# A change to a kernel

A Trainium2 kernel in Tile. Each change is traced through the code before it is run; then its result is given, and at the end why.

## The reference

~~~python
import jax, jax.numpy as jnp
from jax import lax
import numpy as np
D_MODEL = 4096
BATCH = 1
SEQ = 256
DEPTH = 1
N_BRANCHES = 2
POOL_WIDTH = D_MODEL // 2
CONV_WIDTH = D_MODEL // 2
POOL_WINDOWS = (2, 4, 8, 16)
N_POOL_GROUPS = len(POOL_WINDOWS)
POOL_GROUP_DIM = POOL_WIDTH // N_POOL_GROUPS
CONV_K = 3
NORM_EPS = 1e-6
SPLIT_SIZES = (POOL_WIDTH, POOL_WIDTH, CONV_WIDTH, CONV_WIDTH, CONV_WIDTH, CONV_WIDTH,
               N_BRANCHES * D_MODEL)
PROJ_WIDTH = sum(SPLIT_SIZES)
SPLIT_POINTS = tuple(int(v) for v in np.cumsum(SPLIT_SIZES)[:-1])
kernel_name = "hybrid_pool_shortconv_gated_merge"
def rmsnorm(x, w):
    xf = x.astype(jnp.float32)
    y = xf * lax.rsqrt(jnp.mean(xf * xf, axis=-1, keepdims=True) + NORM_EPS)
    return (y * w.astype(jnp.float32)).astype(x.dtype)
def causal_multiscale_pool(u, pool_w, pool_scale):
    b, s, _ = u.shape
    ug = u.reshape(b, s, N_POOL_GROUPS, POOL_GROUP_DIM).astype(jnp.float32)
    cs = lax.cumsum(ug, axis=1)
    cs_pad = jnp.concatenate([jnp.zeros((b, 1, N_POOL_GROUPS, POOL_GROUP_DIM), jnp.float32), cs], axis=1)
    t1 = jnp.arange(1, s + 1, dtype=jnp.float32)
    pooled = []
    for g, w in enumerate(POOL_WINDOWS):
        upper = cs_pad[:, 1:, g]
        lower = jnp.concatenate([jnp.zeros((b, w - 1, POOL_GROUP_DIM), jnp.float32),
                                 cs_pad[:, : s + 1 - w, g]], axis=1)
        count = jnp.minimum(t1, jnp.float32(w))[None, :, None]
        pooled.append((upper - lower) / count - ug[:, :, g])
    pooled = jnp.stack(pooled, axis=2).astype(u.dtype)
    mixed = jnp.einsum('bsgc,gcd->bsgd', pooled, pool_w)
    return mixed.reshape(b, s, POOL_WIDTH) * pool_scale
def causal_gated_shortconv(u, b_gate, c_gate, conv_w, conv_b):
    s = u.shape[1]
    v = c_gate * u
    vpad = jnp.pad(v, ((0, 0), (CONV_K - 1, 0), (0, 0)))
    y = conv_b + sum(conv_w[k] * vpad[:, k:k + s] for k in range(CONV_K))
    return b_gate * y
def setup_inputs(seed: int = 0) -> dict:
    key = jax.random.key(seed)
    ks = jax.random.split(key, 11)
    d = D_MODEL
    x = jax.random.normal(ks[0], (BATCH, SEQ, d), jnp.float32)
    norm_w = 1.0 + 0.02 * jax.random.normal(ks[1], (DEPTH, d), jnp.float32)
    w_in = jax.random.normal(ks[2], (DEPTH, d, PROJ_WIDTH), jnp.float32) * d ** -0.5
    pool_w = jax.random.normal(ks[3], (DEPTH, N_POOL_GROUPS, POOL_GROUP_DIM, POOL_GROUP_DIM), jnp.float32) * POOL_GROUP_DIM ** -0.5
    pool_scale = 1.0 + 0.1 * jax.random.normal(ks[4], (DEPTH, POOL_WIDTH), jnp.float32)
    conv_w = jax.random.normal(ks[5], (DEPTH, CONV_K, CONV_WIDTH), jnp.float32) * CONV_K ** -0.5
    conv_b = 0.02 * jax.random.normal(ks[6], (DEPTH, CONV_WIDTH), jnp.float32)
    gate_b = 0.02 * jax.random.normal(ks[7], (DEPTH, N_BRANCHES, d), jnp.float32)
    w_branch = jax.random.normal(ks[8], (DEPTH, N_BRANCHES, POOL_WIDTH, d), jnp.float32) * POOL_WIDTH ** -0.5
    w_out = jax.random.normal(ks[9], (DEPTH, d, d), jnp.float32) * d ** -0.5
    final_norm_w = 1.0 + 0.02 * jax.random.normal(ks[10], (d,), jnp.float32)
    return {"x": x, "norm_w": norm_w, "w_in": w_in, "pool_w": pool_w,
            "pool_scale": pool_scale, "conv_w": conv_w, "conv_b": conv_b,
            "gate_b": gate_b, "w_branch": w_branch, "w_out": w_out,
            "final_norm_w": final_norm_w}
def reference(x, norm_w, w_in, pool_w, pool_scale, conv_w, conv_b, gate_b, w_branch, w_out, final_norm_w):
    b, s, d = x.shape
    for l in range(DEPTH):
        h = rmsnorm(x, norm_w[l])
        proj = jnp.einsum('bsd,de->bse', h, w_in[l])
        u_p, z_p, u_c, b_c, c_c, z_c, g_logit = jnp.split(proj, SPLIT_POINTS, axis=-1)
        y_pool = causal_multiscale_pool(u_p, pool_w[l], pool_scale[l]) * jax.nn.silu(z_p)
        y_conv = causal_gated_shortconv(u_c, b_c, c_c, conv_w[l], conv_b[l]) * jax.nn.silu(z_c)
        ys = jnp.stack([y_pool, y_conv], axis=2)
        br = jnp.einsum('bsnc,ncd->bsnd', ys, w_branch[l])
        gates = jax.nn.sigmoid(g_logit.reshape(b, s, N_BRANCHES, d) + gate_b[l])
        merged = jnp.sum(gates * br, axis=2)
        x = x + jnp.einsum('bsd,de->bse', merged, w_out[l])
    return rmsnorm(x, final_norm_w)
_drawn_inputs = setup_inputs
def setup_inputs(seed=0):
    import zlib
    import numpy as np
    out = dict(_drawn_inputs(seed))
    spreads = {}
    factors = {'norm_w': 3.857, 'conv_b': 40.237, 'gate_b': 8.0, 'final_norm_w': 8.125, 'pool_scale': 8.0}
    for name, (base, spread) in spreads.items():
        noise = np.random.default_rng([zlib.crc32(name.encode()), seed]).standard_normal(out[name].shape)
        drawn = base * np.exp(spread * noise) if base else spread * noise
        out[name] = __import__('jax').numpy.asarray(drawn.astype(out[name].dtype))
    for name, factor in factors.items():
        out[name] = (out[name] * factor).astype(out[name].dtype)
    return out
~~~

## The kernel

This version passes the check below. Parts that the changes do not touch are left out, as marked.

~~~python
from collections import deque
from contextlib import ExitStack
import concourse.bass as bass
import concourse.tile as tile
from concourse import mybir
from concourse.masks import make_identity
from concourse._compat import with_exitstack
F32 = mybir.dt.float32
F32R = mybir.dt.float32r
BF16 = mybir.dt.bfloat16
AF = mybir.ActivationFunctionType
ALU = mybir.AluOpType
P = 128
T = 256
D = 4096
HALF = D // 2
NU = 1024
NH = 512
EPS = 1e-6
WINDOWS = (2, 4, 8, 16)
KB = 256
NP_X, NS_X = 9, 7
NB = 1
NP_Y, NS_Y = 6, 2
RING = 60
NRAW = 3
AHEAD = 3
TICK = 6
WARM, WARM_1, WARM_2 = 10, 6, 0
DIRECT_LAST = (0, 1)
PACE = 5
TAIL = 3
@with_exitstack
def hybrid_block(ctx: ExitStack, tc: tile.TileContext, x, x_t, norm_t, w_in, pool_w, pool_scale,
                 conv_t, gate_b, w_branch, w_out, final_norm_w, out):
    nc = tc.nc
    xf, of = x[0], out[0]
    win, wbr, wout, pw = w_in, w_branch, w_out, pool_w
    pin = tc.keep_in_program_order
    def act(dst, src, func=AF.Copy, **kw):
        return pin(nc.scalar.activation(dst, src, func, **kw))
    def tt(dst, a, b, op):
        return pin(nc.vector.tensor_tensor(out=dst, in0=a, in1=b, op=op))
    def mul(dst, a, b):
        return tt(dst, a, b, ALU.mult)
    def add(dst, a, b):
        return tt(dst, a, b, ALU.add)
    def sub(dst, a, b):
        return tt(dst, a, b, ALU.subtract)
    def stt(dst, a, s, b, op0, op1, **kw):
        return pin(nc.vector.scalar_tensor_tensor(out=dst, in0=a, scalar=s, in1=b, op0=op0, op1=op1, **kw))
    def load(dst, src):
        return pin(nc.sync.dma_start(dst, src))
    def move(dst, src):
        return pin(nc.gpsimd.dma_start(dst, src))
    const = ctx.enter_context(tc.tile_pool(name="const", bufs=1))
    PSUM = bass.MemoryType.PSUM
    psum = ctx.enter_context(tc.tile_pool(name="psum", bufs=1, space=PSUM))
    dram = ctx.enter_context(tc.tile_pool(name="dram", bufs=1, space=bass.MemoryType.DRAM))
    def sb(name, shape, dt=F32):
        return const.tile(shape, dt, name=name)
    arena = sb("arena", [P, (4 * NP_X + 7 * NS_X + 2 * NB) * KB], F32R)
    ring = sb("ring", [P, RING * KB], F32R)
    raw = sb("raw", [P, NRAW, 2 * NU])
    R = sb("R", [P, 2, NU])
    E = sb("E", [P, 2, NU])
    Y = sb("Y", [P, 2, NU])
    V = sb("V", [P, 2, NH])
# ... lines 69 to 72 left out
    par_n = sb("par_n", [P, 32])
    par = sb("par", [P, 64])
    rin = sb("rin", [P, 2])
    rout = sb("rout", [P, 2])
    ossq = sb("ossq", [P, 2, 6])
    PE0 = psum.tile([P, 2, NH], F32, name="sums0")
    PE1 = [psum.tile([P, NH], F32, name=f"sums1{n}") for n in range(2)]
    PF = [psum.tile([P, NH], F32, name=f"shared{i}") for i in range(4)]
    gates_d = dram.tile([2, 4, P, 2, NU], F32, name="gates_d")
    y_d = dram.tile([2, 2, P, 4, 2, T], F32, name="y_d")
    m_d = dram.tile([4, P, 4, 2, T], F32, name="m_d")
    z_d = dram.tile([2, P, 2, NU], F32, name="z_d")
    o_d = dram.tile([3, P, 2, NU], F32, name="o_d")
    xrows = xf.rearrange("(t p) d -> p t d", p=P)
    xhome = (R, E, Y, R)
    def xc(a, b=None):
        q = flat(xhome[a // 4])[:, a % 4 * 2 * T:((b or a + 1) - 1) % 4 * 2 * T + 2 * T]
        return q if b else q.rearrange("p (k c) -> p k c", k=2)
    def load_x(a, b, queue=None):
        pin((queue or nc.sync).dma_start(xc(a, b), x_t[:, a:b].rearrange("p q k c -> p (q k c)")))
    def flat(q):
        return q.rearrange("p o c -> p (o c)")
    place = {}
    def replace_by(name):
        if place:
            place["stack"].close()
        place["stack"] = stack = ExitStack()
        ctx.enter_context(stack)
        return stack.enter_context(tc.tile_pool(name=name, bufs=1))
    op = replace_by("opening")
    diag, ones, std = (op.tile([P, P], F32, name=n) for n in ("diag", "ones", "std"))
    rbc = op.tile([P, T], F32, name="rbc")
    warm = V[:, 0, 0:P].bitcast(BF16)
    def p_slot(i):
        return arena[:, 4 * KB * i:4 * KB * (i + 1)].rearrange("p (a k t c) -> p a k t c", a=2, k=2, t=2)
    def s_slot(i):
        n = 9 if i < NB else 7
        o = (4 * NP_X + 7 * i + 2 * min(i, NB)) * KB
        return arena[:, o:o + n * KB].rearrange("p (a o c) -> p a o c", a=2, o=n)
    def sp_slot(i):
        o = (4 * NP_X + 7 * i + 2 * min(i, NB)) * KB
        return arena[:, o:o + 4 * KB].rearrange("p (a k t c) -> p a k t c", a=2, k=2, t=2)
    Q3, Q5, Q6, Q7, A12, A22, A11, A21 = range(8)
    class Operand:
        def __init__(self, kind, view, region):
            self.kind, self.view, self.region = kind, view, region
            self.ready = False
    busy = {}
    class Ring:
        def __init__(self, size):
            self.size, self.head, self.live = size, 0, []
        def alloc(self, n):
            at = self.head if self.head + n <= self.size else 0
            for a, m, _, _ in self.live:
                if at < a + m and a < at + n:
                    return None
            if at == 0 and self.head + n > self.size and any(a >= self.head for a, *_ in self.live):
                return None
            block = [at, n, 0, n]
            self.live.append(block)
            self.head = at + n
            return block
        def release(self, block, n):
            block[2] += n
            while self.live and self.live[0][2]:
                first = self.live[0]
                first[0] += first[2]
                first[1] -= first[2]
                first[2] = 0
                if first[1]:
                    break
                self.live.pop(0)
    rg = Ring(RING)
    def piece(block, off, n):
        o = (block[0] + off) * KB
        return ring[:, o:o + n * KB]
    class Step:
        def __init__(self, unit, kind, src=None, op=None, **kw):
            self.unit, self.kind, self.src, self.op = unit, kind, src, op
            self.__dict__.update(kw)
            self.raw = None
            self.ending = False
            self.pre, self.post, self.first = [], [], []
        def micros(self):
# ... lines 157 to 180 left out
                def sums(_):
                    add(tv, q[:, 0:1].to_broadcast([P, 2, NH]), q[:, 1:3])
                def direct(block):
                    self.bd = block
                    d = piece(block, 0, 12).rearrange("p (i a n) -> p i a n", i=3, a=2)
                    self.dh, self.dl = d[:, :, 0], d[:, :, 1]
                    act(self.dh, q[:, 1:4])
                    add(q[:, 0], tv[:, 0], q[:, 2])
                    sub(self.dl, q[:, 1:4], self.dh.bitcast(F32))
                    add(q[:, 1], q[:, 0], q[:, 3])
                def t13(block):
                    self.b13 = block
                    t = piece(block, 0, 8).rearrange("p (i a n) -> p i a n", i=2, a=2)
                    self.h13, self.l13 = t[:, :, 0], t[:, :, 1]
                    act(self.h13, tv)
                    sub(self.l13, tv, self.h13.bitcast(F32))
                def t24(block):
                    self.b24 = block
                    t = piece(block, 0, 8).rearrange("p (i a n) -> p i a n", i=2, a=2)
                    self.h24, self.l24 = t[:, :, 0], t[:, :, 1]
                    act(self.h24, q[:, 0:2])
                    sub(self.l24, q[:, 0:2], self.h24.bitcast(F32))
                return self.pre + self.post + [(0, None, sums), (12, None, direct), (8, None, t13), (8, None, t24)]
            if self.kind == "B":
                def parts(block):
                    self.block = block
                    self.h = piece(block, 0, 8).rearrange("p (t n) -> p t n", t=2)
                    self.l = piece(block, 8, 8).rearrange("p (t n) -> p t n", t=2)
                    act(self.h, R)
                    sub(self.l, R, self.h.bitcast(F32))
                return [(16, lambda: self.unit.flags.get("base"), parts)]
            if self.kind == "M":
                g = self.g
                e = E.rearrange("p a n -> p (a n)")[:, g * 1024:(g + 1) * 1024].rearrange(
                    "p (k t) -> p k t", k=4)
                def weights(block):
                    self.bw = block
                    self.h = piece(block, 0, 8).rearrange("p (k n) -> p k n", k=4)
                    self.l = piece(block, 8, 8).rearrange("p (k n) -> p k n", k=4)
                    q = r.rearrange("p (k n) -> p k n", k=4)
                    act(self.h, q)
                    sub(self.l, q, self.h.bitcast(F32))
                def pooled(block):
                    self.ba = block
                    self.ah = piece(block, 0, 4).rearrange("p (k t) -> p k t", k=4)
                    self.al = piece(block, 4, 4).rearrange("p (k t) -> p k t", k=4)
                    act(self.ah, e)
                    sub(self.al, e, self.ah.bitcast(F32))
                return [(16, None, weights), (8, lambda: self.unit.flags.get(f"pooled{g}"), pooled)]
        def groups(self):
            gs = []
            if self in steps[0:2]:
                for n in range(2):
                    order = ((0, 0), (1, 0), (0, 1), (1, 1), (2, 0), (2, 1)) if self is steps[0] and n == 0 else (
                        [(i, k) for i in range(3) for k in range(2)])
                    for i, k in order:
                            for t in range(2):
                                ah, al = self.op.standing(k, t)
                                h, l = self.h[n][:, k], self.l[n][:, k]
                                gs.append([("E", t, n), [((ah, h), (al, h), (ah, l))[i]], None])
                    gs[-1][2] = [(self.blocks[n], 8)]
            elif self.kind == "P":
                order = [(t, n) for n in self.halves for t in self.toks]
                if self.ending:
                    order = [(t, n) for t in self.toks for n in self.halves]
                for t, n in order:
                    mm = []
                    for k in range(2):
                        ah, al = self.op.standing(k, t)
                        h, l = self.h[n][:, k], self.l[n][:, k]
                        mm += [(ah, h), (ah, l), (al, h)]
                    gs.append([("E", t, n), mm, None])
                    if self.final and t == self.toks[-1]:
                        gs[-1][2] = [(self.blocks[n], 8)]
            elif self.kind == "S":
                prods = {"M1": (A11, self.dh, self.dl, 0, ("F", 0, 0)),
                         "N3": (Q3, self.dh, self.dl, 1, ("E", 0, 0)),
                         "M2": (A12, self.dh, self.dl, 2, ("E", 0, 1)),
# ... lines 259 to 266 left out
                for nm in order:
# ... lines 268 to 272 left out
                    done = left[id(block)] == block[3]
                    gs.append([bank, mm, [(block, block[3] if self.closing else 4)] if done or not self.closing else None])
            return gs
    class Unit:
        def __init__(self, name, src, seq, ops, epi, scaled=False, before=None, dst=None):
            self.name, self.scaled, self.before, self.epi, self.dst = name, scaled, before, epi, dst or R
            self.flags = {}
            self.halves = False
            self.steps = []
            for kind, i in seq:
                if kind in "PS":
                    self.steps.append(Step(self, kind, src(i), ops[i],
                                           toks=(0, 1), halves=(0, 1), final=True, closing=False))
                elif kind == "B":
                    self.steps.append(Step(self, "B", band=i))
# ... lines 288 to 304 left out
        def closed(self, *banks):
            return all(self.seen.get(b, 0) == self.total.get(b, 0) for b in banks)
    SHARED = [("F", t, n) for t in range(2) for n in range(2)]
    def bank_of(b):
        kind, t, n = b
        return PF[2 * t + n] if kind == "F" else PE1[n] if t else PE0[:, n]
    def shared(i):
        return PF[i]
    def evacuate(u, t):
        dst = E if u.s else u.dst
        kw = dict(scale=rin[:, t:t + 1]) if u.scaled else {}
        if t == 0:
            act(dst[:, t], PE0.rearrange("p n c -> p (n c)"), **kw)
        else:
            for n in range(2):
                act(dst[:, t, n * NH:(n + 1) * NH], PE1[n], **kw)
    def joins(u):
        u.flags["joined"] = True
        def q(t, n):
            return u.dst[:, t, n * NH:(n + 1) * NH]
        def first():
            act(q(0, 1), shared(0))
            add(q(1, 0), q(0, 1), shared(3))
        return [first, lambda: add(q(1, 1), q(1, 0), shared(2)), lambda: sub(q(0, 0), shared(1), q(1, 0)),
                lambda: sub(q(1, 0), q(0, 0), shared(2))]
    def join(u):
        for f in joins(u):
            f()
    def halves(fn):
        return [lambda t=t: fn(t) for t in range(2)]
    def combine(u):
        d = u.dst
        if u.s:
            if not u.flags.get("joined"):
                join(u)
            if u.halves:
                queue.extend(halves(lambda t: add(d[:, t], d[:, t], E[:, t])))
            else:
                add(d, d, E)
        u.flags["base"] = True
    def transposes(src, done):
        items = []
        for j in range(4):
            def f(j=j):
                for i in range(2):
                    for t in range(2):
                        c = (2 * j + i) * P
                        pin(nc.tensor.transpose(shared(j)[:, i * T + t * P:i * T + (t + 1) * P],
                                                src[:, t, c:c + P], ident))
                done(j)
            items.append(f)
        return items
    def pairs(items):
        return [lambda a=a, b=b: (a(), b()) for a, b in zip(items[::2], items[1::2])]
    def put(dst, src):
        for k in range(2):
            move(dst[:, :, 1 - k], src.rearrange("p (q k) t -> p q k t", k=2)[:, :, k])
    def chan(tile_):
        return tile_.rearrange("p a n -> p (a n)").rearrange("p (b t) -> p b t", t=T)
    def bankview(j):
        return shared(j).rearrange("p (b t) -> p b t", t=T)
    def gap(n):
        return [None] * n
    def sigmoid_mul():
        return gap(4) + [lambda: act(E, R, AF.Sigmoid)] + gap(1) + [lambda: mul(R, R, E)]
    units = []
    def make_ops(np_, ns_, p_regions, s_regions):
        ops = []
        for i in range(np_):
            r = p_regions[i]
            v = p_slot(r[1]) if r[0] == "p" else sp_slot(r[1])
            ops.append(Operand("P", v, r))
        for i in range(ns_):
            ops.append(Operand("S", s_slot(s_regions[i][1]), s_regions[i]))
        return ops
    def standing_p(o):
        return lambda k, t: (o.view[:, 0, 1 - k, t], o.view[:, 1, 1 - k, t])
    def standing_s(o, places):
        return lambda k, t: (o.view[:, 0, places[k][t]], o.view[:, 1, places[k][t]])
# ... lines 384 to 387 left out
    y_ops = [make_ops(NP_Y, NS_Y, pl[n * NP_Y:(n + 1) * NP_Y], [("s", NB + n * NS_Y + i) for i in range(NS_Y)])
             for n in range(2)]
    m_ops = make_ops(NP_X, NS_X, [("p", i) for i in range(NP_X)], [("s", i) for i in range(NS_X)])
    def in_place(o):
        return Operand("P", sp_slot(o.region[1]), o.region)
    y_last = [y_ops[n][:NP_Y] + [in_place(o) for o in y_ops[n][NP_Y:]] for n in range(2)]
    all_ops = list(dict.fromkeys(x_ops + y_ops[0] + y_ops[1] + y_last[0] + y_last[1] + m_ops))
    for o in all_ops:
        o.standing = standing_p(o)
    def direct_at(i):
        return 7 if i < NP_X + NB else 0
# ... lines 399 to 403 left out
    def sequence(np_, ns_):
        ps, ss = list(range(np_)), list(range(np_, np_ + ns_))
        seq = [("P", ps.pop(0)) for _ in range(np_ - max(ns_ - 1, 0) if ns_ else np_)]
        while ss:
            seq.append(("S", ss.pop(0)))
            if ps:
                seq.append(("P", ps.pop(0)))
        return seq
    def spread_sequence(ns_, first=1, last=1):
        n = NP_X + NS_X
        ps, ss = list(range(n - ns_)), list(range(n - ns_, n))
        at = {first + (2 * i + 1) * (n - first - last) // (2 * ns_) for i in range(ns_)}
        return [("S", ss.pop(0)) if i in at else ("P", ps.pop(0)) for i in range(n)]
    few = NS_X - NB
    def late_sequence(ns_):
        n = NP_X + NS_X
        ps, ss = list(range(n - ns_)), list(range(n - ns_, n))
        seq = [("P", ps.pop(0)) for _ in range(n - 2 * ns_ + 1)]
        while ss:
            seq.append(("S", ss.pop(0)))
            if ps:
                seq.append(("P", ps.pop(0)))
        return seq
    seq_even = spread_sequence(NS_X)
    seq_late = late_sequence(few)
    seq_turned = spread_sequence(NS_X, 5)
    seq_0 = [("P", i) for i in range(NP_X + NS_X)]
    seq_y = sequence(NP_Y, NS_Y)
    seq_yp = [("P", i) for i in range(ny)]
    def in_unit(name, col, epi, seq=None, **kw):
        def src(i):
            return win[col // NU, i]
        units.append(Unit(name, src, seq or seq_late, x_ops, epi, scaled=True, **kw))
        return units[-1]
    def conv_units(c, first=False):
        base = 2 * HALF + c * NU
        def c_epi(u):
            items = gap(1) + [lambda: mul(R, R, Y)] + gap(8)
            def taps(j):
                v, y = bankview(j), chan(Y)
                for i in range(2):
                    b = 2 * j + i
                    kb = 8 * c + b
                    act(y[:, b], v[:, i], AF.Identity, scale=par[:, 32 + kb:33 + kb], bias=par[:, 48 + kb:49 + kb])
                for i in range(2):
                    b = 2 * j + i
                    kb = 8 * c + b
                    for s in (1, 2):
                        col = 16 * (2 - s) + kb
                        stt(y[:, b, s:], v[:, i, 0:T - s], par[:, col:col + 1], y[:, b, s:], ALU.mult, ALU.add)
            for f in transposes(R, taps):
                items += [f, None]
            return items
        def gate(j):
            y = chan(Y)[:, 2 * j:2 * j + 2]
            mul(y, bankview(j), y)
        def z_epi(u):
            return sigmoid_mul() + [lambda: move(z_d[c], R)]
        def b_epi(u):
            return [lambda: move(E, z_d[c])] + gap(6) + [lambda: mul(R, R, E)] + gap(4) + transposes(R, gate) + [
                lambda: put(y_d[1, c], chan(Y))]
        in_unit(f"cu{c}", base, lambda u: [], seq=seq_0 if first else seq_turned, dst=Y)
        in_unit(f"cc{c}", base + 2 * HALF, c_epi, seq=seq_even if c else None)
        in_unit(f"cz{c}", base + 3 * HALF, z_epi)
        in_unit(f"cb{c}", base + HALF, b_epi, seq=seq_even)
    def pool_units(c):
        def z_epi(u):
            return sigmoid_mul() + [
                lambda: move(E[:, 0], pool_scale[0, None, c * NU:(c + 1) * NU].to_broadcast([P, NU]))
            ] + gap(5) + [lambda: mul(Y, R, E[:, 0:1].to_broadcast([P, 2, NU]))]
        in_unit(f"pz{c}", HALF + c * NU, z_epi, seq=None if c else seq_turned)
        in_unit(f"pu{c}", c * NU, lambda u: [])
        return units[-1]
    def make_bands(c):
        if c == 0:
            pool = replace_by("bands")
            place.update(bands=pool.tile([P, 2, T], F32R, name="bands"), edge=pool.tile([P, 2, P], F32R, name="edge"))
            for t in range(16):
                pin(nc.gpsimd.memset(ic[:, t:t + 1], 1.0 / (t + 1)))
        bands, edge = place["bands"], place["edge"]
        for g in range(2):
            w = WINDOWS[2 * c + g]
            fb = flat(sa[:, 2 * g:2 * g + 2])
            pin(nc.gpsimd.memset(fb[:, 0:P], 1.0))
            pin(nc.gpsimd.affine_select(out=fb[:, 0:P], in_=fb[:, 0:P], pattern=[[-1, P]], base=0,
                                        channel_multiplier=1, compare_op=ALU.is_ge, fill=0.0))
            pin(nc.gpsimd.affine_select(out=fb[:, 0:P], in_=fb[:, 0:P], pattern=[[1, P]], base=w - 1,
                                        channel_multiplier=-1, compare_op=ALU.is_ge, fill=0.0))
            pin(nc.vector.tensor_reduce(out=cnt[:, g:g + 1], in_=fb[:, 0:P], axis=mybir.AxisListType.X, op=ALU.add))
            pin(nc.gpsimd.memset(fb, 1.0))
            pin(nc.gpsimd.affine_select(out=fb, in_=fb, pattern=[[1, T]], base=0, channel_multiplier=-1,
                                        compare_op=ALU.is_ge, fill=0.0))
            pin(nc.gpsimd.affine_select(out=fb, in_=fb, pattern=[[-1, T]], base=w - 1, channel_multiplier=1,
                                        compare_op=ALU.is_ge, fill=0.0))
            stt(edge[:, g], ident, -float(w), fb[:, 0:P], ALU.mult, ALU.add)
            pin(nc.vector.tensor_scalar(out=cnt[:, g:g + 1], in0=cnt[:, g:g + 1], scalar1=-1.0, scalar2=None,
                                        op0=ALU.mult))
            stt(bands[:, g, 0:P], ident, cnt[:, g:g + 1], fb[:, 0:P], ALU.mult, ALU.add)
            pin(nc.vector.tensor_copy(bands[:, g, P:T], fb[:, P:T]))
    def band_sums(st):
        c = st.band
        for b in range(8):
# ... lines 506 to 508 left out
            bands, edge = place["bands"], place["edge"]
            pin(nc.tensor.matmul(o, st.h[:, 0, cs], bands[:, g], start=True, stop=False))
            pin(nc.tensor.matmul(o, st.l[:, 0, cs], bands[:, g], start=False, stop=False))
            pin(nc.tensor.matmul(o[:, P:T], st.h[:, 1, cs], edge[:, g], start=False, stop=False))
            pin(nc.tensor.matmul(o[:, P:T], st.l[:, 1, cs], edge[:, g], start=False, stop=True))
        rg.release(st.block, 16)
        e = chan(E)
        for i in range(2):
            w = WINDOWS[2 * c + i]
            for j in (2 * i, 2 * i + 1):
                act(e[:, 2 * j:2 * j + 2], bankview(j), scale=1.0 / w)
                mul(e[:, 2 * j:2 * j + 2, 0:w - 1], bankview(j)[:, :, 0:w - 1],
                    ic[:, None, 0:w - 1].to_broadcast([P, 2, w - 1]))
            st.unit.flags[f"pooled{i}"] = True
    def mix(st):
        g = st.g
        for t in range(2):
            o = shared(2 * g + t)
            ts = slice(t * P, (t + 1) * P)
            for k in range(4):
                for i, (a, b) in enumerate(((st.ah, st.h), (st.ah, st.l), (st.al, st.h))):
                    pin(nc.tensor.matmul(o, a[:, k, ts], b[:, k], start=(k, i) == (0, 0), stop=(k, i) == (3, 2)))
        rg.release(st.bw, 16)
        rg.release(st.ba, 8)
        cs = slice(g * NH, (g + 1) * NH)
        for t in range(2):
            mul(R[:, t, cs], shared(2 * g + t), Y[:, t, cs])
        if g == 1:
            c = st.c
            def copy(j):
                act(chan(E)[:, 2 * j:2 * j + 2], bankview(j))
            queue.extend(gap(3) + transposes(R, copy) + [lambda: put(y_d[0, c], chan(E))])
    def gate_unit(n, c, before=None):
        def start():
            if before:
                before()
            move(Y[:, 0], gate_b[0, n, None, c * NU:(c + 1) * NU].to_broadcast([P, NU]))
        def epi(u):
            return gap(1) + halves(lambda t: add(R[:, t], R[:, t], Y[:, 0])) + gap(3) + [
                lambda: act(R, R, AF.Sigmoid), lambda: move(gates_d[n, c], R)]
        seq = {(0, 0): seq_late, (1, 3): spread_sequence(few)}.get((n, c), seq_even)
        u = in_unit(f"g{n}_{c}", 6 * HALF + n * D + c * NU, epi, seq=seq, before=start)
        u.halves = True
        return u
    def branch_unit(n, c):
        def epi(u):
            if n == 0:
                return gap(2) + [lambda: mul(Y, R, Y)]
            items = [lambda: move(E, gates_d[n, c])] + gap(7)
            def copy(j):
                act(chan(Y)[:, 2 * j:2 * j + 2], bankview(j))
            return items + [lambda: mul(R, R, E), None, lambda: add(R, R, Y)] + gap(5) + pairs(
                transposes(R, copy)) + [
                lambda: c < 3 and put(m_d[c], chan(Y)), lambda: merged.update({c: now[0] + (STORED if c < 3 else 0)})]
        def src(i):
            return wbr[n, c, i]
        direct = c == 3 and n in DIRECT_LAST
        units.append(Unit(f"b{n}_{c}", src, seq_yp if direct else seq_y, y_last[n] if direct else y_ops[n], epi,
                          before=None if n else lambda: move(Y, gates_d[n, c])))
        return units[-1]
    merged = {}
    def out_unit(c):
        cs = slice(c * NU, (c + 1) * NU)
        def start():
            move(Y[:, 0], final_norm_w[None, cs].to_broadcast([P, NU]))
        def epi(u):
            def square():
                for t in range(2):
                    act(E[:, t], R[:, t], AF.Square, accum_out=ossq[:, t, c:c + 1])
            return [lambda: move(E, xrows[:, :, cs])] + gap(10) + halves(lambda t: add(R[:, t], R[:, t], E[:, t])) + gap(3) + [
                square] + halves(lambda t: mul(R[:, t], R[:, t], Y[:, 0])) + [lambda: move(o_d[c], R)]
        def src(i):
            return wout[c, i]
        seq = seq_even if c else seq_late
        if c == 3:
            seq = spread_sequence(NS_X, 1, TAIL)
        units.append(Unit(f"o{c}", src, seq, m_ops, epi, before=start))
        units[-1].halves = True
        return units[-1]
    def fill_p(o, src):
        act(o.view[:, 0], src)
        sub(o.view[:, 1], src, o.view[:, 0].bitcast(F32))
        o.ready = True
    def sums_s(q, parts):
        a12, a22, a11, a21 = parts
        sub(q[:, Q5], a21, a22)
        sub(q[:, Q6], q[:, Q5], a11)
        sub(q[:, Q7], a11, a21)
        add(q[:, Q3], a12, q[:, Q6])
    def fill_s(o, parts, groups):
        sums_s(sa, parts)
# ... lines 600 to 609 left out
        o.ready = True
    def fill_direct(o, src):
        if o.kind == "P":
            for k in range(2):
                act(o.view[:, 0, 1 - k], src[:, k])
            for k in range(2):
                sub(o.view[:, 1, 1 - k], src[:, k], o.view[:, 0, 1 - k].bitcast(F32))
            o.ready = True
        else:
            fill_s(o, [src[:, 1, 0], src[:, 1, 1], src[:, 0, 0], src[:, 0, 1]], [(A12, src[:, 1]), (A11, src[:, 0])])
    stages = [sa[:, 4:8]]
    class Fill:
        def __init__(self, o, src, free, ready):
            self.o, self.free, self.ready, self.src = o, free, ready, src
            self.at = self.st = None
        def fetch(self, st):
            self.at, self.st = now[0], st
            move(flat(st), self.src)
        def fill(self):
            if self.o.kind == "P":
                fill_p(self.o, self.st.rearrange("p (k t) c -> p k t c", k=2))
            else:
                fill_s(self.o, [self.st[:, k] for k in range(4)], [(A12, self.st)])
    class Direct:
        def __init__(self, o, src, free, ready):
            self.o, self.free, self.ready, self.src = o, free, ready, src
            self.at, self.st = None, None
        def fill(self):
            fill_direct(self.o, self.src)
    fills = deque()
    now, filled, units_done = [0], [0], [False]
    LANDING, STORED = 6, 7
    def pop_fill(force=False):
# ... lines 643 to 653 left out
        if st is not None and to_come:
            nxt = next((f for f in to_come if f.free()), None if used else to_come[0])
            if nxt is not None:
                nxt.fetch(st)
    def later(o, src, free, ready):
        fills.append(Fill(o, src, free, ready))
    conv_units(0, first=True)
# ... lines 661 to 679 left out
        seq = psteps[0:3] + [b] + psteps[3:5] + ms + psteps[5:7]
# ... lines 681 to 698 left out
    last = units[-1]
    assert all(s.kind == "P" for s in last.steps[-TAIL:])
    tail = last.steps[-TAIL:]
    for u in units:
        u.steps[-1].ending = True
    def uses(o):
        return sum(1 for s in steps if s.op is o)
    for o in all_ops:
        o.left = uses(o)
    def freed(prev):
        return lambda: prev is None or prev.left == 0
    by_region = {o.region: o for o in x_ops}
    pin(nc.vector.memset(warm, 0.0))
    make_identity(nc, ident)
    pin(nc.gpsimd.memset(ones, 1.0))
    def warm_up(n):
        for _ in range(n):
            pin(nc.tensor.matmul(shared(3)[:, 0:2 * P], warm[:, 0:P], warm, start=True, stop=True))
    warm_up(WARM)
    pin(nc.scalar.dma_start(par_n, norm_t))
    pin(nc.vector.memset(rout, 0.0))
    act(rout, rout)
    sums_x = shared(2)[:, 0:2]
    def rstd():
        m, d = sb("mean", [P, 2]), sb("dev_x", [P, 2])
        pin(nc.vector.tensor_scalar(out=m, in0=sums_x, scalar1=1.0 / D, scalar2=EPS, op0=ALU.mult, op1=ALU.add))
        act(d, m, AF.Sqrt)
        pin(nc.vector.reciprocal(out=rin, in_=d))
        mul(m, m, rin)
        stt(m, m, -0.5, rin, ALU.mult, ALU.mult)
        stt(rin, m, 1.5, rin, ALU.add, ALU.mult)
    sq = sa.rearrange("p o c -> p (o c)")
    def square(c):
        src = xc(2 * c, 2 * c + 2)
        if c == 0:
            act(sq, src, AF.Square)
        else:
            act(flat(V), src, AF.Square)
            add(sq, sq, flat(V))
        if c == 7:
            add(sq[:, 0:2 * T], sq[:, 0:2 * T], sq[:, 2 * T:])
    def sum_squares():
        for t in range(2):
            for k in range(2):
                pin(nc.tensor.matmul(sums_x[:, t:t + 1], sq[:, k * T + t * P:k * T + (t + 1) * P], ones[:, 0:1],
                                     start=k == 0, stop=k == 1))
    def diagonals():
        for t, q in enumerate((diag, std)):
            pin(nc.vector.tensor_scalar(out=q, in0=ident, scalar1=rin[:, t:t + 1], scalar2=None, op0=ALU.mult))
    def spread():
        for t, q in enumerate((diag, std)):
            pin(nc.tensor.matmul(shared(2)[:, t * P:(t + 1) * P], ones, q, start=True, stop=True))
    def spread_out():
        pin(nc.vector.tensor_copy(rbc, shared(2)[:, 0:T]))
        pin(nc.vector.reciprocal(out=std, in_=rbc[:, 0:P]))
    def col(p, k):
        return par_n[:, 2 * p + k:2 * p + k + 1]
    def x_direct(p):
        o = x_ops[p]
        b = xc(p)
        for part in range(2):
            for k in range(2):
                q = b[:, k].rearrange("p (t c) -> p t c", t=2)
                if o.kind == "P":
# ... lines 763 to 770 left out
                else:
                    stt(l, q, col(p, k), h.bitcast(F32), ALU.mult, ALU.subtract)
        o.ready = True
    def x_sums(p):
        d = direct_at(p)
        h, l = (x_ops[p].view[:, part].bitcast(F32) for part in range(2))
        add(sa[:, A12:A12 + 2], h[:, A12:A12 + 2], l[:, A12:A12 + 2])
        add(sa[:, A11:A11 + 2], h[:, d:d + 2], l[:, d:d + 2])
        both = sa[:, A12:A12 + 4].rearrange("p (k t) c -> p k (t c)", k=2)
        mul(both, both, rbc[:, None].to_broadcast([P, 2, T]))
        sums_s(sa, [sa[:, i] for i in (A12, A22, A11, A21)])
        mul(sa[:, Q3], sa[:, Q3], std)
    def x_parts(p):
        o = x_ops[p]
        for a, b in ((0, 4), (A11, A21)):
            act(o.view[:, 0, a:b], sa[:, a:b])
        for a, b in ((0, 4), (A11, A21)):
            sub(o.view[:, 1, a:b], sa[:, a:b], o.view[:, 0, a:b].bitcast(F32))
    def before(i, fn, *args):
        steps[i].pre.append((0, None, lambda _: fn(*args)))
    def after(i, fn, *args):
        steps[i].post.append((0, None, lambda _: fn(*args)))
    def at(i, fn, *args):
        steps[i].first.append(lambda: fn(*args))
    squares = {2: 0, 3: 1, 4: 2, 5: 3, 6: 4, 7: 5, 8: 6, 9: 7}
    seconds = {14: 10, 15: 11, 16: 12, 17: 13, 19: 14, 21: 15, 28: 9}
    n0 = len(units[0].steps)
    for i in range(1, n0):
        before(i, x_direct, i)
    for i, c in squares.items():
        after(i, square, c)
    before(6, load_x, 12, 16)
    before(6, move, par, conv_t)
    at(10, sum_squares)
    at(10, rstd)
    at(10, diagonals)
    at(10 + 1, spread)
    at(10 + 1, spread_out)
    for i, p in seconds.items():
        before(i, x_sums, p)
        after(i, x_parts, p)
    before(33, make_bands, 0)
    loaded = [s for s in steps if s.src is not None]
    for i, s in enumerate(loaded):
        s.load_index = i
    state = dict(limit=0, nl=0, np=0, micros=None, prepared=0, now=0, mm=0)
    queue = deque()
    def issue_load(s):
        i = s.load_index
        r = raw[:, i % NRAW]
        if s.kind == "M":
            load(r.rearrange("p (k n) -> p k n", k=4), s.src)
        elif i == 0:
            q = r.rearrange("p (k n) -> p k n", k=2)
            load(q[:, 0, 0:NH], s.src[:, 0, 0:NH])
            load_x(0, 1)
            load(q[:, 1, 0:NH], s.src[:, 1, 0:NH])
            load(q[:, :, NH:NU], s.src[:, :, NH:NU])
        else:
            load(r.rearrange("p (k n) -> p k n", k=2), s.src)
        s.raw = r
    x_with = {0: (1, 2), 1: (2, 4), 3: (4, 6), 4: (6, 8), 5: (8, 10), 6: (10, 12)}
    def pump():
        while True:
            moved = False
            nl = state["nl"]
            if nl < len(loaded) and (nl < NRAW or loaded[nl - NRAW].prepared):
                issue_load(loaded[nl])
                state["nl"] += 1
                if nl in x_with:
                    load_x(*x_with[nl])
                moved = True
            i = state["np"]
            if i < len(steps) and i <= state["limit"]:
                s = steps[i]
                if s.src is None or s.raw is not None:
                    if state["micros"] is None:
                        state["micros"] = deque(s.micros())
                    if state["micros"]:
                        size, guard, fn = state["micros"][0]
                        if guard is None or guard():
                            block = rg.alloc(size) if size else True
                            if block is not None:
                                state["micros"].popleft()
                                fn(block)
                                moved = True
                    if not state["micros"]:
                        s.prepared = True
                        state["micros"] = None
                        state["np"] += 1
                        moved = True
            if not moved:
                return
    for s in steps:
        s.prepared = False
    def tick():
        if queue:
            f = queue.popleft()
            if f:
                f()
        pop_fill()
    def multiply(u, st, group):
        b, mm, release = group
        ps = bank_of(b)
        for lhs, rhs in mm:
            n = u.seen.get(b, 0)
            pin(nc.tensor.matmul(ps, lhs, rhs, start=n == 0, stop=n == u.total[b] - 1))
            u.seen[b] = n + 1
        for block, n in release or ():
            rg.release(block, n)
        state["mm"] += len(mm)
    def after_group(u, b):
        if b[0] == "E" and u is not last:
            t = b[1]
            if u.closed(("E", t, 0), ("E", t, 1)) and not u.flags.get(f"e{t}"):
                u.flags[f"e{t}"] = True
                evacuate(u, t)
        while state["mm"] >= TICK:
            state["mm"] -= TICK
            tick()
        state["limit"] = state["now"] + min(AHEAD, state["now"] + 1)
        pump()
    pump()
    warm_up(WARM_1)
    def order_of(seq):
        return [i for _, i in seq]
    def queue_fills():
        owner = dict(by_region)
        def place_of(o):
            prev, owner[o.region] = owner[o.region], o
            return freed(prev)
        def from_y(n, o, i):
            later(o, y_d[n, i // 4][:, i % 4].rearrange("p k t -> p (k t)"), place_of(o), lambda: n == 0 or units_done[0])
        def from_m(o, i):
            c = i // 4
            if c < 3:
                later(o, m_d[c][:, i % 4].rearrange("p k t -> p (k t)"), place_of(o),
                      lambda: c in merged and now[0] >= merged[c])
            else:
                src = chan(Y)[:, 2 * (i % 4):2 * (i % 4) + 2].rearrange("p k (t c) -> p k t c", t=2)
                fills.append(Direct(o, src, place_of(o), lambda: 3 in merged))
        for n in range(2):
            for i in order_of(seq_y):
                from_y(n, y_ops[n][i], i)
        for n in DIRECT_LAST:
            for i in range(NP_Y, ny):
                from_y(n, y_last[n][i], i)
        for i in order_of(seq_late):
            from_m(m_ops[i], i)
    def run_step(u, st):
        if st.kind == "B":
            band_sums(st)
            state["mm"] += 10
            after_group(u, ("F", 0, 0))
            return
        if st.kind == "M":
            mix(st)
            state["mm"] += 24
            after_group(u, ("F", 0, 0))
            return
        for f in st.first:
            f()
        while not st.op.ready:
            pop_fill(True)
        gs = st.groups()
        for i, g in enumerate(gs):
            multiply(u, st, g)
            if i == len(gs) - 1:
                st.op.left -= 1
            if st is not steps[0] or i >= len(gs) // 2 - 1:
                after_group(u, g[0])
            if st is steps[0] and i == len(gs) // 2 - 1:
                warm_up(WARM_2)
    for u in units:
        if u is units[units.index(last_x) + 1]:
            units_done[0] = True
        if u.name == "pu1":
            make_bands(1)
        if u is last_x:
            stages.append(replace_by("more").tile([P, 4, P], F32, name="sb"))
# ... lines 951 to 953 left out
        for st in u.steps:
# ... lines 955 to 960 left out
            pump()
            if u.before and st is u.steps[len(u.steps) * 3 // 4]:
                assert not queue, u.name
                u.before()
# ... lines 965 to 973 left out
    def unpark(c):
        i = last_raw + c
        parked[c] = raw[:, i % NRAW].rearrange("p (t n) -> p t n", t=2)
        load(parked[c], o_d[c])
# ... lines 978 to 1004 left out
    pre, pre_h, var_h, dev = (sb(name, [P, 2]) for name in ("pre", "pre_h", "var_h", "dev"))
    def ts(dst, a, s1, s2, op0, op1=ALU.bypass):
        pin(nc.vector.tensor_scalar(out=dst, in0=a, scalar1=s1, scalar2=s2, op0=op0, op1=op1))
    def finish_half(t, n):
        w = NH // (1 + n)
        for i in range(1 + n):
            cs = slice(n * NH + i * w, n * NH + (i + 1) * w)
            add(R[:, t, cs], bank_of(("E", t, n))[:, i * w:(i + 1) * w], R[:, t, cs])
            act(V[:, n, i * w:(i + 1) * w], R[:, t, cs], AF.Square, accum_out=ossq[:, t, 3 + n + i:4 + n + i])
        if n == 0:
            mul(E[:, t, 0:NH], R[:, t, 0:NH], Y[:, 0, 0:NH])
    def finish(t):
        q, h, r, s, v = (a[:, t:t + 1] for a in (pre, pre_h, rout, dev, var_h))
        part = ossq[:, t, 5:6]
        pin(nc.vector.tensor_reduce(out=q, in_=ossq[:, t:t + 1, 0:5], axis=mybir.AxisListType.X, op=ALU.add))
        ts(h, q, -0.5 / D, -0.5 * EPS, ALU.mult, ALU.add)
        ts(q, q, 1.0 / D, EPS, ALU.mult, ALU.add)
        act(s, part, AF.Sqrt, scale=1.0 / D, bias=q)
        ts(v, part, -0.5 / D, h, ALU.mult, ALU.add)
        pin(nc.vector.reciprocal(out=r, in_=s))
        ts(v, v, r, r, ALU.mult, ALU.mult)
        ts(r, v, 1.5, r, ALU.add, ALU.mult)
        for c, queue_ in ((0, nc.sync), (1, nc.scalar), (2, nc.sync), (3, nc.sync)):
            if c == 1:
                act(parked[c][:, t], parked[c][:, t], scale=r)
            elif c == 0:
                for n in range(2):
                    v = parked[c][:, t, n * NH:(n + 1) * NH]
                    pin(nc.vector.tensor_scalar(out=v, in0=v, scalar1=r, scalar2=None, op0=ALU.mult))
                    pin(queue_.dma_start(of[t * P:(t + 1) * P, n * NH:(n + 1) * NH], v))
                continue
            elif c == 2:
                pin(nc.vector.tensor_scalar(out=parked[c][:, t], in0=parked[c][:, t], scalar1=r, scalar2=None, op0=ALU.mult))
            else:
                pin(nc.vector.tensor_scalar(out=E[:, t, 0:NH], in0=E[:, t, 0:NH], scalar1=r, scalar2=None, op0=ALU.mult))
                stt(E[:, t, NH:NU], R[:, t, NH:NU], r, Y[:, 0, NH:NU], ALU.mult, ALU.mult)
            pin(queue_.dma_start(of[t * P:(t + 1) * P, c * NU:(c + 1) * NU], E[:, t] if c == 3 else parked[c][:, t]))
    for t in range(2):
        for ns in ((0, 1),) if t == 0 else ((0,), (1,)):
            for st in tail:
                st.toks, st.halves, st.final = (t,), ns, (t, ns[-1]) == (1, 1)
                while not st.op.ready:
                    pop_fill(True)
                for g in st.groups():
                    multiply(last, st, g)
            for n in ns:
                finish_half(t, n)
        finish(t)
_OUTS = [((1, 256, 4096), "float32")]
def _layout(i):
    import numpy as _np
    def by_step(w, pairs, units):
        return w.reshape(pairs, 2, P, units, NU).transpose(3, 0, 2, 1, 4)
    return {
        "x": i["x"],
        "x_t": i["x"][0].T.reshape(D // T, 2, P, T).transpose(2, 0, 1, 3),
        "norm_t": i["norm_w"][0].reshape(-1, P).T,
        "w_in": by_step(i["w_in"][0], D // T, -1),
        "pool_w": i["pool_w"][0].reshape(4, 4, P, NH).transpose(0, 2, 1, 3),
        "pool_scale": i["pool_scale"],
        "conv_t": _np.concatenate([i["conv_w"][0].reshape(-1, P), i["conv_b"][0].reshape(-1, P)]).T,
        "gate_b": i["gate_b"],
        "w_branch": _np.stack([by_step(w, HALF // T, -1) for w in i["w_branch"][0]]),
        "w_out": by_step(i["w_out"][0], D // T, -1),
        "final_norm_w": i["final_norm_w"],
    }
def kernel(**inputs):
    import numpy as _np
    import concourse.bacc as _bacc
    import concourse.tile as _tile
    from concourse import mybir as _mybir
    from concourse.bass_utils import run_bass_kernel_spmd as _run
    nc = _bacc.Bacc("TRN2", target_bir_lowering=False, num_devices=1)
    arrays, args = {}, []
    for name, a in _layout({n: _np.asarray(a) for n, a in inputs.items()}).items():
        a = _np.ascontiguousarray(a)
        arrays[f"in_{name}_dram"] = a
        args.append(nc.dram_tensor(f"in_{name}_dram", a.shape, _mybir.dt.from_np(a.dtype), kind="ExternalInput").ap())
    for i, (shape, dtype) in enumerate(_OUTS):
        dt = _mybir.dt.from_np(_np.dtype(dtype))
        args.append(nc.dram_tensor(f"out_{i}_dram", shape, dt, kind="ExternalOutput").ap())
    with _tile.TileContext(nc) as tc:
        hybrid_block(tc, *args)
    r = _run(nc, [arrays], core_ids=[0])
    return r.results[0]["out_0_dram"]
~~~

## The check

Each version is built for the chip and then run in the instruction-level simulator with its race detector on. The run must end, and the outputs must be finite and agree with the reference within bounds. A version can fail by a data race, a semaphore race, a deadlock, NaN or inf, wrong values, a read of memory that it has not written, or a refusal by the build. The simulator fills memory that was never written with NaN and refuses most reads of bytes that still belong to an earlier tile. Tile gives a tile its slot at its first write; tiles of one tag take their slots in the order in which the code first writes them, while other ready work may be reordered; a deadlock over slots is found when the kernel is built. The race detector takes semaphore waits and drains, with what follows from them, as order. Queue order serves between TensorE's matmuls and transposes, except in the row-tile case below; on another engine it does not order a compute instruction's write after an earlier compute instruction's read, whatever the distance. It also counts as data races, when nothing orders them, two engines on one PSUM bank and 32-partition quadrant, reads included; two matmuls from different row tiles of one tiling mode into one bank and quadrant; and two Pool instructions in which different Q7 cores both read or both write the same 16 partitions, the cores being counted from each operand's start partition. A wait on an engine's compute instruction covers its earlier compute instructions. Most reads of SBUF or PSUM bytes last written under another tensor's name are refused, padding included.

## Change 1, to the kernel above

~~~diff
--- before.py
+++ after.py
@@ -31,7 +31,7 @@
 PACE = 5
 TAIL = 3
 @with_exitstack
-def hybrid_block(ctx: ExitStack, tc: tile.TileContext, x, x_t, norm_t, w_in, pool_w, pool_scale,
+def hybrid_block(ctx: ExitStack, tc: tile.TileContext, x, x_t, norm_t, w_first, w_in, pool_w, pool_scale,
                  conv_t, gate_b, w_branch, w_out, final_norm_w, out):
     nc = tc.nc
     xf, of = x[0], out[0]
@@ -234,10 +234,10 @@
                     order = ((0, 0), (1, 0), (0, 1), (1, 1), (2, 0), (2, 1)) if self is steps[0] and n == 0 else (
                         [(i, k) for i in range(3) for k in range(2)])
                     for i, k in order:
-                            for t in range(2):
-                                ah, al = self.op.standing(k, t)
-                                h, l = self.h[n][:, k], self.l[n][:, k]
-                                gs.append([("E", t, n), [((ah, h), (al, h), (ah, l))[i]], None])
+                        for t in range(2):
+                            ah, al = self.op.standing(k, t)
+                            h, l = self.h[n][:, k], self.l[n][:, k]
+                            gs.append([("E", t, n), [((ah, h), (al, h), (ah, l))[i]], None])
                     gs[-1][2] = [(self.blocks[n], 8)]
             elif self.kind == "P":
                 order = [(t, n) for n in self.halves for t in self.toks]
@@ -462,7 +462,7 @@
         def b_epi(u):
             return [lambda: move(E, z_d[c])] + gap(6) + [lambda: mul(R, R, E)] + gap(4) + transposes(R, gate) + [
                 lambda: put(y_d[1, c], chan(Y))]
-        in_unit(f"cu{c}", base, lambda u: [], seq=seq_0 if first else seq_turned, dst=Y)
+        in_unit(f"cu{c}", base, lambda u: [], seq=seq_0 if first else spread_sequence(NS_X, 4), dst=Y)
         in_unit(f"cc{c}", base + 2 * HALF, c_epi, seq=seq_even if c else None)
         in_unit(f"cz{c}", base + 3 * HALF, z_epi)
         in_unit(f"cb{c}", base + HALF, b_epi, seq=seq_even)
@@ -554,10 +554,10 @@
         def epi(u):
             if n == 0:
                 return gap(2) + [lambda: mul(Y, R, Y)]
-            items = [lambda: move(E, gates_d[n, c])] + gap(7)
+            items = [lambda: move(E, gates_d[n, c])] + gap(8)
             def copy(j):
                 act(chan(Y)[:, 2 * j:2 * j + 2], bankview(j))
-            return items + [lambda: mul(R, R, E), None, lambda: add(R, R, Y)] + gap(5) + pairs(
+            return items + [lambda: mul(R, R, E), lambda: add(R, R, Y)] + gap(5) + pairs(
                 transposes(R, copy)) + [
                 lambda: c < 3 and put(m_d[c], chan(Y)), lambda: merged.update({c: now[0] + (STORED if c < 3 else 0)})]
         def src(i):
@@ -736,12 +736,11 @@
             act(flat(V), src, AF.Square)
             add(sq, sq, flat(V))
         if c == 7:
-            add(sq[:, 0:2 * T], sq[:, 0:2 * T], sq[:, 2 * T:])
+            for n in (2 * T, T):
+                add(sq[:, 0:n], sq[:, 0:n], sq[:, n:2 * n])
     def sum_squares():
         for t in range(2):
-            for k in range(2):
-                pin(nc.tensor.matmul(sums_x[:, t:t + 1], sq[:, k * T + t * P:k * T + (t + 1) * P], ones[:, 0:1],
-                                     start=k == 0, stop=k == 1))
+            pin(nc.tensor.matmul(sums_x[:, t:t + 1], sq[:, t * P:(t + 1) * P], ones[:, 0:1], start=True, stop=True))
     def diagonals():
         for t, q in enumerate((diag, std)):
             pin(nc.vector.tensor_scalar(out=q, in0=ident, scalar1=rin[:, t:t + 1], scalar2=None, op0=ALU.mult))
@@ -800,7 +799,7 @@
     for i, c in squares.items():
         after(i, square, c)
     before(6, load_x, 12, 16)
-    before(6, move, par, conv_t)
+    before(6, load, par, conv_t)
     at(10, sum_squares)
     at(10, rstd)
     at(10, diagonals)
@@ -822,10 +821,10 @@
             load(r.rearrange("p (k n) -> p k n", k=4), s.src)
         elif i == 0:
             q = r.rearrange("p (k n) -> p k n", k=2)
-            load(q[:, 0, 0:NH], s.src[:, 0, 0:NH])
+            load(q[:, 0, 0:NH], w_first[0, 0])
             load_x(0, 1)
-            load(q[:, 1, 0:NH], s.src[:, 1, 0:NH])
-            load(q[:, :, NH:NU], s.src[:, :, NH:NU])
+            load(q[:, 1, 0:NH], w_first[0, 1])
+            load(q[:, :, NH:NU], w_first[1].rearrange("k p n -> p k n"))
         else:
             load(r.rearrange("p (k n) -> p k n", k=2), s.src)
         s.raw = r
@@ -899,8 +898,9 @@
         def place_of(o):
             prev, owner[o.region] = owner[o.region], o
             return freed(prev)
-        def from_y(n, o, i):
-            later(o, y_d[n, i // 4][:, i % 4].rearrange("p k t -> p (k t)"), place_of(o), lambda: n == 0 or units_done[0])
+        def from_y(n, o, i, ready=None):
+            later(o, y_d[n, i // 4][:, i % 4].rearrange("p k t -> p (k t)"), place_of(o),
+                  ready or (lambda: n == 0 or units_done[0]))
         def from_m(o, i):
             c = i // 4
             if c < 3:
@@ -914,7 +914,7 @@
                 from_y(n, y_ops[n][i], i)
         for n in DIRECT_LAST:
             for i in range(NP_Y, ny):
-                from_y(n, y_last[n][i], i)
+                from_y(n, y_last[n][i], i, lambda: all(o.ready for q in y_ops for o in q))
         for i in order_of(seq_late):
             from_m(m_ops[i], i)
     def run_step(u, st):
@@ -1059,6 +1059,7 @@
         "x": i["x"],
         "x_t": i["x"][0].T.reshape(D // T, 2, P, T).transpose(2, 0, 1, 3),
         "norm_t": i["norm_w"][0].reshape(-1, P).T,
+        "w_first": i["w_in"][0][:T, :NU].reshape(2, P, 2, NH).transpose(2, 0, 1, 3),
         "w_in": by_step(i["w_in"][0], D // T, -1),
         "pool_w": i["pool_w"][0].reshape(4, 4, P, NH).transpose(0, 2, 1, 3),
         "pool_scale": i["pool_scale"],
~~~

### Trace

1. Hunks in order.
 - Signature: `w_first` enters between `norm_t` and `w_in`.
 - `groups`: an indentation change only.
 - `cu1`: its sequence goes from `seq_turned` (first=5) to `spread_sequence(NS_X, 4)`. This touches F banks and the standing operands.
 - `branch_unit` epilogue: `gap(7)` becomes `gap(8)` and the `None` between `mul` and `add` goes. This touches R, E, Y.
 - `square`/`sum_squares`: a second fold over `sq`, and one matmul per `t` into `sums_x` (bank PF[2]).
 - `par` load moves from the gpsimd queue to the sync queue.
 - `issue_load`, i == 0: the raw slot 0 pieces come from `w_first`.
 - `from_y`: optional `ready`. The `y_last` refills take `all(o.ready ...)`.
 - `_layout`: the new entry `w_first`.

2. Signature. The dict order of `_layout` is x, x_t, norm_t, w_first, w_in, pool_w, and so on. `args` is appended in that order, followed by `out`. `hybrid_block(tc, *args)` therefore binds each name to its own array, and the position matches.

3. The indentation hunk. The loop over `t` still holds three statements, and `gs[-1][2]` stays outside the `i, k` loop. The groups are unchanged.

4. `cu1` sequence. n=16, ns=7, first=4, last=1 gives 4 + (2i+1)*11//14, which is 4, 6, 7, 9, 11, 12, 14. These are seven distinct places, so nine P and seven S are popped, and the last step stays P. Before, the places were 5, 7, 8, 10, 11, 12, 14.
 Can a queued transpose of the preceding unit still write an F bank when the first S step begins? Suppose the preceding unit is `cb0`. Its items are move (0), gaps 1 to 6, mul 7, gaps 8 to 11, transposes 12 to 15, put 16. Four P steps are 4*24 = 96 matmuls, at least 16 ticks at TICK=6, so item 15 is popped by the end of step 3 if the epilogue is enqueued directly. If the unprinted lines put a combining item ahead of it, item 15 slides by one into the S step. The enqueuing code, `insert` and the unit order around here are left out, so this stays an unconfirmed margin. E is free by then, since `mul(R, R, E)` is item 7. Y is rewritten only by the joins and evacuations at the end of `cu1`.

5. Branch epilogue. Old count before the transposes: 1+7+1+1+1+5 = 16. New: 1+8+1+1+5 = 16. The pairs stay at items 16 and 17, and `merged` keeps its place. The mul and add now sit in neighbouring ticks on VectorE with R between them, a read after write between two same-engine instructions that Tile tracks and orders by semaphore. The load into E gets one more tick to land. No hazard here.

6. Squares. `sq` is `sa` flattened. `xc(2c, 2c+2)` spans two chunks of 2*256, so 1024 columns ordered (chunk, k, token).
 n = 512: columns 0..511 += 512..1023, summing the chunks.
 n = 256: columns 0..255 += 256..511, summing k.
 After this, column j holds the sum for token j. The matmul for t takes `sq[:, t*P:(t+1)*P]` against `ones[:, 0:1]`, K = 128, output [128, 1]. The old pair of matmuls summed the same values in PSUM.
 Does the second `start=True` damage column 0? By the Trainium skill's PSUM page, the first-matmul flag clears bits, not data, and nothing is accumulated into column 0 afterwards. Within each add the output equals in0 exactly and in1 is disjoint. Both folds are right.

7. `par` load. `before(6, load, par, conv_t)` calls `load(par, conv_t)`. `par` is [128, 64] and `conv_t` is (3*16 + 16) rows of 128 transposed, giving [128, 64]. It is a plain fp32 copy, which the sync queue may issue. The first reader is `c_epi` of `cc0`, a unit later, and Tile gives it the wait on the DMA.

8. `w_first`, shapes. The layout takes `w_in[0][:T, :NU]`, [256, 1024], reshapes it to (k=2, p=128, n=2, c=512) and transposes by (2, 0, 1, 3) to (n, k, p, c). `w_first[0, 0]` is [128, 512] into `q[:, 0, 0:NH]`. `w_first[0, 1]` goes into `q[:, 1, 0:NH]`. `w_first[1].rearrange("k p n -> p k n")` is [128, 2, 512] into `q[:, :, NH:NU]`. Halves and k agree, and all 2048 columns of the raw slot are written. Shapes raise no refusal.

9. `w_first`, which columns? The replaced source was `s.src` of the first loaded step. The first unit is appended by `conv_units(0, first=True)`, and its first `in_unit` is `cu0` with `base = 2 * HALF + c * NU` = 4096. `src(i)` returns `win[col // NU, i]` = `win[4, 0]`. `by_step` gives `w.reshape(16, 2, P, units, NU).transpose(3, 0, 2, 1, 4)`, so `win[4, 0]` is rows 0..255 and columns 4096..5119 of w_in. Rows agree with `[:T]`; columns do not. `[:T, :NU]` is columns 0..1023, the u_p part, which `pu0` uses with col = 0.
 Could the first unit be another one? `seq_0` is all P and given only to `first=True`, and the pre-hooks `before(i, x_direct, i)` for `n0 = len(units[0].steps)` prepare the 16 operands in that order. The opening is thus `cu0`. Step 0 of it, with `x_ops[0]`, multiplies the right x rows by the wrong weight columns.

10. Effect of step 9. u_c for channels 0..1023 should be the sum over 4096 rows. 256 of these rows use unrelated weights of equal variance. The error has variance 2*256/4096 = 1/8 of u_c's own, about 35 percent in rms. It enters v = c_c*u_c, then y_conv's first half, the branch product and every output column. Later steps load from `s.src` and do not repair it. All values stay finite.

11. `from_y` ready. Called for n in 0, 1 and i = 6, 7 of `y_last`; the condition wants all `y_ops` ready. Those with i < NP_Y are shared with `y_last`, and the in-place ones are new operands outside `y_ops`, so no entry waits on itself. The `y_ops` fills are queued ahead. Their readiness arrives before `b0_3` and `b1_3` need the refills, each of which also asks for `prev.left == 0`. `pop_fill` is partly left out, so its scan order cannot be traced. No cycle shows in the printed lines.

12. Ranking. The certain fault on every schedule is the source of `w_first`: the array holds the first 1024 columns where `cu0` needs columns 4096 to 5119. Nothing about it is a race or an unwritten read. The F bank margin in step 4 is only possible. The forecast is finite outputs that differ from the reference beyond the bounds.

Verdict before the run: it gives wrong values (chance of passing: 3 in 100).

### Result

The version gave wrong values.

~~~text
output 0 (1, 256, 4096): relative error 2.263e-01 (under 2e-2 is asked for); farthest at (0, 79, 3634): -8.647482872009277 for 6.650346755981445
~~~

## Trying a fix

Step 9 of the trace found this: `w_first` holds columns 0 to 1023 of `w_in`, where step 0 of `cu0` needs 4096 to 5119. The relative error 2.263e-01 against 2e-2, finite, farthest at (0, 79, 3634), fits wrong weights for 256 of 4096 rows spreading into every output column.

~~~diff
--- before.py
+++ after.py
@@ -1060,5 +1060,5 @@
         "x_t": i["x"][0].T.reshape(D // T, 2, P, T).transpose(2, 0, 1, 3),
         "norm_t": i["norm_w"][0].reshape(-1, P).T,
-        "w_first": i["w_in"][0][:T, :NU].reshape(2, P, 2, NH).transpose(2, 0, 1, 3),
+        "w_first": i["w_in"][0][:T, 2 * HALF:2 * HALF + NU].reshape(2, P, 2, NH).transpose(2, 0, 1, 3),
         "w_in": by_step(i["w_in"][0], D // T, -1),
         "pool_w": i["pool_w"][0].reshape(4, 4, P, NH).transpose(0, 2, 1, 3),
~~~

The slice now covers rows 0 to 255 and columns 4096 to 5119, the same numbers as `win[4, 0]`, and its shape (2, 2, 128, 512) is unchanged, so the three loads fill raw slot 0 as before the change. No space or count moves. What remains is a possible second fault: in the shifted `cu1` sequence, whose margin rests on left-out lines, or in the gated refills. Both look sound in the printed code. Chance of passing: 92 in 100.

The patched version passed the check.

The pass confirms that the slice was the only fault the check met: the opening still loads from `w_first`, now with the right columns. The patch cures the fault and gives up no part of the change. The forecast's doubt about the `cu1` margin rested on left-out lines. No hunk was tested alone, and the patched version was not run on a chip.

## Why change 1 failed

The rule comes from the code alone: a repacked copy must hold the block that the replaced source held. Before the change the first load took its rows and columns from `s.src`, which `src(i)` builds from the unit's own `col`, so the two could not drift apart. A chip would compute the same wrong product, because the host array itself is wrong (not run).

The trace in hindsight. The trace's forecast was right, by the real cause. Step 9 decided it, and step 10's fraction of 1/8, about 35 percent rms in u_c, recounts correctly, as do the places 4, 6, 7, 9, 11, 12, 14 in step 4 and the 16 items in step 5. A detail of step 9 is false and one of step 4 very likely is, and neither bears on the verdict. Step 9 says the `before(i, x_direct, i)` hooks prepare the 16 operands, but `range(1, n0)` gives 15, without operand 0. Step 4 says evacuations rewrite Y, but in `cu1`, which has S steps, `dst = E if u.s else u.dst` very likely picks E (the line that sets `u.s` is left out), and Y is written by the joins and by `combine`.

Step 4's preceding unit and enqueuing, and step 11's order of fills, rested on left-out lines. The patched version keeps both the `cu1` sequence and the new `ready` condition, so the check meets no fault in them. It also keeps the second fold of `sq`, the `par` load on the sync queue and the reordered branch epilogue, and the check meets none there either.

To carry over. When a load is redirected to a newly packed host array, compute the row and column range of the source it replaces, through the unit's column offset and index, and compare it with the slice in the packing code; matching shapes prove nothing about the columns.
